# A change to a kernel

A Trainium2 kernel in raw Bass. Each change is traced through the code before it is run; then its result is given, and at the end why.

## The inputs

From the reference program:

~~~python
D_MODEL = 1024
BATCH = 1
SEQ = 2048
DEPTH = 1
DEC_BATCH = 8
DEC_SEQ = 8
PAST_LEN = 4096
PAGE_SIZE = 128
RET_HEADS = 4
RET_DK = 128
RET_DV = 128
RET_WIDTH = RET_HEADS * RET_DV
RET_CHUNK = 128
MLA_HEADS = 8
MLA_NOPE = 64
MLA_ROPE = 32
MLA_V = 64
MLA_WIDTH = MLA_HEADS * MLA_V
Q_LORA = 384
KV_LORA = 256
Q_BLOCK = 128
ROPE_BASE = 10000.0
EPS = 1e-6
N_IN = 2 * RET_HEADS * RET_DK + 2 * RET_WIDTH + Q_LORA + KV_LORA + MLA_ROPE + MLA_WIDTH + 2 * D_MODEL
kernel_name = 'retention_mla_gated_hybrid_step'
_drawn_inputs = setup_inputs
def setup_inputs(seed: int = 0) -> dict:
    key = jax.random.key(seed)
    ks = jax.random.split(key, 20)
    f32 = jnp.float32
    n_pages = PAST_LEN // PAGE_SIZE
    n_pool = (5 * DEC_BATCH * n_pages) // 4
    def nrm(k, shape, scale):
        return jax.random.normal(k, shape, f32) * scale
    x_prompt = nrm(ks[0], (BATCH, SEQ, D_MODEL), 1.0)
    x_sample = nrm(ks[1], (DEC_BATCH, DEC_SEQ, D_MODEL), 1.0)
    cache_kv_latent = nrm(ks[2], (DEPTH, n_pool, PAGE_SIZE, KV_LORA), 1.0)
    cache_k_rope = nrm(ks[3], (DEPTH, n_pool, PAGE_SIZE, MLA_ROPE), 1.0)
    state_retention = nrm(ks[4], (DEPTH, DEC_BATCH, RET_HEADS, RET_DK, RET_DV), 0.5)
    page_table = jax.random.permutation(ks[5], n_pool)[:DEC_BATCH * n_pages].reshape(DEC_BATCH, n_pages).astype(jnp.int32)
    norm_gain = 1.0 + nrm(ks[6], (DEPTH, D_MODEL), 0.02)
    w_in = nrm(ks[7], (DEPTH, D_MODEL, N_IN), D_MODEL ** -0.5)
    q_norm_gain = 1.0 + nrm(ks[8], (DEPTH, Q_LORA), 0.02)
    kv_norm_gain = 1.0 + nrm(ks[9], (DEPTH, KV_LORA), 0.02)
    w_uq = nrm(ks[10], (DEPTH, Q_LORA, MLA_HEADS * (MLA_NOPE + MLA_ROPE)), Q_LORA ** -0.5)
    w_uk = nrm(ks[11], (DEPTH, KV_LORA, MLA_HEADS, MLA_NOPE), KV_LORA ** -0.5)
    w_uv = nrm(ks[12], (DEPTH, KV_LORA, MLA_HEADS, MLA_V), KV_LORA ** -0.5)
    w_branch_ret = nrm(ks[13], (DEPTH, RET_WIDTH, D_MODEL), RET_WIDTH ** -0.5)
    w_branch_mla = nrm(ks[14], (DEPTH, MLA_WIDTH, D_MODEL), MLA_WIDTH ** -0.5)
    w_out = nrm(ks[15], (DEPTH, D_MODEL, D_MODEL), D_MODEL ** -0.5)
    final_norm_gain = 1.0 + nrm(ks[16], (D_MODEL,), 0.02)
    return {'x_prompt': x_prompt, 'x_sample': x_sample,
            'cache_kv_latent': cache_kv_latent, 'cache_k_rope': cache_k_rope,
            'state_retention': state_retention, 'page_table': page_table,
            'norm_gain': norm_gain, 'w_in': w_in, 'q_norm_gain': q_norm_gain,
            'kv_norm_gain': kv_norm_gain, 'w_uq': w_uq, 'w_uk': w_uk, 'w_uv': w_uv,
            'w_branch_ret': w_branch_ret, 'w_branch_mla': w_branch_mla, 'w_out': w_out,
            'final_norm_gain': final_norm_gain}
def setup_inputs(seed=0):
    import zlib
    import numpy as np
    out = dict(_drawn_inputs(seed))
    spreads = {}
    factors = {'cache_kv_latent': 7.208,
     'cache_k_rope': 8.0,
     'q_norm_gain': 8.0,
     'kv_norm_gain': 2.719,
     'final_norm_gain': 2.86}
    for name, (base, spread) in spreads.items():
        noise = np.random.default_rng([zlib.crc32(name.encode()), seed]).standard_normal(out[name].shape)
        drawn = base * np.exp(spread * noise) if base else spread * noise
        out[name] = __import__('jax').numpy.asarray(drawn.astype(out[name].dtype))
    for name, factor in factors.items():
        out[name] = (out[name] * factor).astype(out[name].dtype)
    return out
~~~

## The kernel

This version passes the check below. Parts that the changes do not touch are left out, as marked.

~~~python
import math
from contextlib import ExitStack
import numpy as np
import concourse.bass as bass
from concourse import mybir
F32 = mybir.dt.float32
F32R = mybir.dt.float32r
I32 = mybir.dt.int32
ALU = mybir.AluOpType
ACT = mybir.ActivationFunctionType
AX = mybir.AxisListType
ds = bass.ds
P = 128
D_MODEL, SEQ, DEC_B, DEC_T, PAST = 1024, 2048, 8, 8, 4096
# ... lines 15 to 84 left out
def front(nc, T):
# ... lines 86 to 119 left out
    with ExitStack() as ctx:
# ... lines 121 to 183 left out
        (first, consts, memset, halves, squared, squared_v, mean, rs, scaled, turned, h_his, h_los, w_his, w_los, z_mm, sig, z_v, z_a,
         p_in, p_hi, p_lo, pe_up) = (sem("a_" + x) for x in (
# ... lines 186 to 192 left out
        S = {x: sem("m_" + x) for x in names}
# ... lines 194 to 431 left out
        def _(g_):
# ... lines 433 to 446 left out
            def tile(e, k):
# ... lines 448 to 457 left out
                elif k == -2:
# ... lines 459 to 462 left out
                    g_.tensor_tensor(qk_lo[:, :, 0:w], zqk, qk_hi[:, :, 0:w].bitcast(F32), ALU.subtract).then_inc(S["qkl"], 1)
                elif k == -1:
                    done(g_, "cgh", e)
                    g_.tensor_tensor(cg_lo[:, :, 0:w], zcq, cg_hi[:, :, 0:w].bitcast(F32), ALU.subtract).then_inc(S["cgl"], 1)
# ... lines 467 to 474 left out
                elif k == (2 if sample else 3):
                    done(g_, "ah", e)
                    g_.tensor_tensor(a_lo[0:w, :, 0:w], am[0:w, :, 0:w], a_hi[0:w, :, 0:w].bitcast(F32), ALU.subtract).then_inc(S["al"], 1)
# ... lines 478 to 481 left out
                elif k == 7 and not sample:
                    done(g_, "sh", e)
                    g_.tensor_tensor(st_lo[:], st[:], st_hi[:].bitcast(F32), ALU.subtract).then_inc(S["sl"], 1)
                elif k == (29 if sample else 8):
                    done(g_, "roh", e)
                    g_.tensor_tensor(ro_lo[:, :, 0:w], zg[:, :, 0:w], ro_hi[:, :, 0:w].bitcast(F32), ALU.subtract).then_inc(S["rol"], 1)
# ... lines 488 to 510 left out
        def _(a):
# ... lines 512 to 521 left out
            def high_h(s, k):
                a.wait_ge(turned, NKT * s + min(s, 1) + k + 1)
                a.activation(h_hi[:, k, 0:ST], bk[:, turn_bank(s, k), :], ACT.Copy, scale=gain[:, k:k + 1]).then_inc(h_his, 1)
            def high_w(i):
# ... lines 526 to 530 left out
                a.activation(w_hi[:, i % 2, :, 0:m], w_raw[:, i % 2, :, 0:m], ACT.Copy).then_inc(w_his, 1)
# ... lines 532 to 536 left out
            def evict(s, c, b):
# ... lines 538 to 540 left out
                if c == PE_TILE:
                    a.wait_ge(z_mm, q + 1)
                    a.wait_ge(squared, 4 * s + 3)
                    a.activation(sg[0:m, b, 0:n], bk[m:2 * m, q % 3, 0:n], ACT.Copy).then_inc(pe_up, 1)
# ... lines 545 to 558 left out
            def copy(out, src, name):
                a.activation(out, src, ACT.Copy).then_inc(S[name], 1)
# ... lines 561 to 564 left out
            def tile(e, k):
# ... lines 566 to 589 left out
                elif k == 1:
# ... lines 591 to 595 left out
                    if sample:
                        for h in range(RH):
                            i = a.activation(kt_hi[0:w, h], grid(B4)[0:w, h], ACT.Copy, scale=GAMMA[h] ** DEC_T)
# ... lines 599 to 604 left out
                    for x in range(2):
                        i = a.activation(qs[0:w, 4 * x:4 * x + 4], bk[0:w, B2 + x, 0:4 * QD].rearrange("p (h d) -> p h d", d=QD),
                                         ACT.Copy, scale=rstd[0:w, 1:2])
# ... lines 608 to 622 left out
                if k == 3 and not sample:
# ... lines 624 to 628 left out
                    a.activation(pe_hi[:], bk[0:ROPE, B1, KL:KL + P], ACT.Copy)
                    copy(ct_hi[:, :, n % 2], bk[:, B1, 0:KL].rearrange("p (c t) -> p c t", c=KC), "cth")
                elif k == 5:
# ... lines 632 to 639 left out
                    for x in range(2):
                        out = qd_hi[0:NOPE] if sample else qt_hi[0:QD]
                        rows = slice(0, NOPE if sample else QD)
                        i = a.activation(out[:, 4 * x:4 * x + 4], bk[rows, B2 + x, 0:4 * w].rearrange("p (h t) -> p h t", t=w), ACT.Copy)
                        if sample:
                            i = a.activation(by_seq(qd_hi)[:, 4 * x:4 * x + 4], turned_rows(x), ACT.Copy)
# ... lines 646 to 656 left out
                elif k == 7 and not sample:
                    done(a, "hr", e)
                    for h in range(RH):
                        i = a.activation(os[:, h], os[:, h], ACT.Copy, scale=hr[:, h:h + 1])
                    i.then_inc(S["on"], 1)
                    if n % 2:
                        done(a, "kn", e)
                        a.activation(kn_hi[0], pairs(B2), ACT.Copy)
# ... lines 665 to 674 left out
                if sample:
                    if k >= 6 and k % 2 == 0 and (k - 6) // 2 < UNITS:
# ... lines 677 to 681 left out
                        a.activation(ss_hi, state[j % 2], ACT.Copy).then_inc(s_high, 1)
# ... lines 683 to 696 left out
            for k in range(NKT):
                a.wait_ge(turned, NKT + 1)
                a.activation(h_hi[:, k, ST:ST + NS], bk[:, 3, k * NS:(k + 1) * NS], ACT.Copy, scale=gain[:, k:k + 1]).then_inc(h_his, 1)
            load_w(2)
            for g in range(LAST):
# ... lines 702 to 709 left out
                if k is not None:
# ... lines 711 to 713 left out
                    a.activation(PIECES[k][0], piece_raw(k), ACT.Copy, scale=q_gain[:, k:k + 1] if k < QC else 1.0).then_inc(p_hi, 1)
# ... lines 715 to 718 left out
                if g == LQ + 14:
                    a.wait_ge(lq_in, 16)
                    done(a, "o", LQ_TILE - 1)
                    a.activation(ukt_hi, ukt_raw, ACT.Copy).then_inc(lq_hi, 1)
                for c in range(KC):
                    if g == LQ + 22 + 2 * c:
                        a.wait_ge(lq_made, KC)
                        a.wait_ge(st_q, 32 * LQ_TILE)
                        a.activation(ql[c][:, :, 0:NS].rearrange("p b (h t) -> p h b t", h=NH),
                                     bk[:, B0 + c].rearrange("p (h b t) -> p h b t", h=NH, b=DEC_B), ACT.Copy).then_inc(lq_oh, 1)
# ... lines 729 to 732 left out
        def _(v):
# ... lines 734 to 752 left out
            def low_h(s, k):
                v.wait_ge(h_his, NKT * s + NKT * min(s, 1) + k + 1)
                v.scalar_tensor_tensor(h_lo[:, k, 0:ST], bk[:, turn_bank(s, k), :], gain[:, k:k + 1], h_hi[:, k, 0:ST].bitcast(F32),
                                       ALU.mult, ALU.subtract).then_inc(h_los, 1)
            def low_w(i):
# ... lines 758 to 760 left out
                v.tensor_tensor(low, w_raw[:, i % 2, :, 0:m], w_hi[:, i % 2, :, 0:m].bitcast(F32),
                                ALU.subtract).then_inc(w_los, 1)
# ... lines 763 to 780 left out
            def low(out, src, hi, name):
                v.tensor_tensor(out, src, hi.bitcast(F32), ALU.subtract).then_inc(S[name], 1)
# ... lines 783 to 786 left out
            def tile(e, k):
# ... lines 788 to 801 left out
                elif k == 0:
# ... lines 803 to 817 left out
                    v.tensor_tensor(ke[0:w, 0:16], ka[0:w, 0:16], kb[0:w, 16:32], ALU.subtract)
# ... lines 819 to 821 left out
                elif k == 1:
                    done(v, "kth", e)
                    if sample:
                        for h in range(RH):
                            i = v.scalar_tensor_tensor(kt_lo[0:w, h], grid(B4)[0:w, h], GAMMA[h] ** DEC_T, kt_hi[0:w, h].bitcast(F32),
                                                       ALU.mult, ALU.subtract)
# ... lines 828 to 838 left out
                    v.tensor_tensor(x[:, :, 0, :], ra[0:w, :, 0, :], rb[0:w, :, 1, :], ALU.subtract)
# ... lines 840 to 849 left out
                elif k == 3 and not sample:
                    done(v, "cth", e)
                    v.tensor_tensor(pe_lo[:], bk[0:ROPE, B1, KL:KL + P], pe_hi[:].bitcast(F32), ALU.subtract)
# ... lines 853 to 863 left out
                elif k == 5:
# ... lines 865 to 867 left out
                    for x in range(2):
                        i = v.tensor_tensor(out[:, 4 * x:4 * x + 4], bk[rows, B2 + x, 0:4 * w].rearrange("p (h t) -> p h t", t=w),
                                            hi[:, 4 * x:4 * x + 4].bitcast(F32), ALU.subtract)
                        if sample:
                            i = v.tensor_tensor(by_seq(qd_lo)[:, 4 * x:4 * x + 4], turned_rows(x),
                                                by_seq(qd_hi)[:, 4 * x:4 * x + 4].bitcast(F32), ALU.subtract)
# ... lines 874 to 883 left out
                elif k == 7 and not sample:
                    if n % 2:
                        done(v, "knh", e)
                        done(v, "red", e)
                        v.tensor_tensor(kn_lo[0], pairs(B2), kn_hi[0].bitcast(F32), ALU.subtract)
# ... lines 889 to 895 left out
                if sample:
                    if k >= 6 and k % 2 == 0 and (k - 6) // 2 < UNITS:
                        j = (k - 6) // 2
                        v.wait_ge(s_high, j + 1)
                        v.tensor_tensor(ss_lo, state[j % 2], ss_hi.bitcast(F32), ALU.subtract).then_inc(s_low, 1)
# ... lines 901 to 936 left out
            for k in range(NKT):
                v.wait_ge(h_his, 2 * NKT)
                v.scalar_tensor_tensor(h_lo[:, k, ST:ST + NS], bk[:, 3, k * NS:(k + 1) * NS], gain[:, k:k + 1],
                                       h_hi[:, k, ST:ST + NS].bitcast(F32), ALU.mult, ALU.subtract).then_inc(h_los, 1)
            for g in range(LAST):
# ... lines 942 to 949 left out
                if k is not None:
# ... lines 951 to 953 left out
                    v.scalar_tensor_tensor(PIECES[k][1], piece_raw(k), q_gain[:, k:k + 1] if k < QC else 1.0, PIECES[k][0].bitcast(F32),
                                           ALU.mult, ALU.subtract).then_inc(p_lo, 1)
# ... lines 956 to 962 left out
                if g == LQ + 15:
                    v.wait_ge(lq_hi, 1)
                    v.tensor_tensor(ukt_lo, ukt_raw, ukt_hi.bitcast(F32), ALU.subtract).then_inc(lq_lo, 1)
                for c in range(KC):
                    if g == LQ + 23 + 2 * c:
                        v.wait_ge(lq_oh, c + 1)
                        v.tensor_tensor(ql[c][:, :, NS:2 * NS].rearrange("p b (h t) -> p h b t", h=NH),
                                        bk[:, B0 + c].rearrange("p (h b t) -> p h b t", h=NH, b=DEC_B),
                                        ql[c][:, :, 0:NS].rearrange("p b (h t) -> p h b t", h=NH).bitcast(F32),
                                        ALU.subtract).then_inc(lq_ol, 1)
# ... lines 973 to 1188 left out
def attend_paged(nc, T, ident, head, uv, ol):
# ... lines 1190 to 1192 left out
    with ExitStack() as ctx:
# ... lines 1194 to 1217 left out
        S = {x: sem("p_" + x) for x in groups + units + seqs + thirds}
# ... lines 1219 to 1295 left out
        def _(g):
# ... lines 1297 to 1309 left out
            def values_low(b, u, j):
# ... lines 1311 to 1317 left out
                g.tensor_tensor(nat[t % 3][1][0:rows, 0:n], src, nat[t % 3][0][0:rows, 0:n].bitcast(F32), ALU.subtract).then_inc(S["nl"], 1)
# ... lines 1319 to 1330 left out
        def _(a):
            a.wait_ge(consts, 48)
            def keys_high(b, u, j):
# ... lines 1334 to 1338 left out
                a.activation(rt[s][:, 0:rw], bk[:, 2, 0:rw], ACT.Copy, scale=flip[:, 0:1]).then_inc(S["lth"], 1)
                for c in range(2):
                    third(a, "tq", b, j, 1 + c)
                    a.activation(lt[s][0][:, c, 0:w], bk[:, c, 0:w], ACT.Copy).then_inc(S["lth"], 1)
# ... lines 1343 to 1353 left out
            def probs_high(b, u, m):
# ... lines 1355 to 1358 left out
                if m + 1 < NU:
                    a.activation(pt[s][:, :, :, 0:NS].rearrange("p g k q -> p k g q"),
                                 bk[:, 5].rearrange("p (k g q) -> p k g q", k=G, g=2), ACT.Copy).then_inc(S["pth"], 1)
                else:
                    a.activation(pt[s][0:DEC_T, 0, 0, 0:NS], bk[0:DEC_T, 5, 0:NS], ACT.Copy).then_inc(S["pth"], 1)
            def values_high(b, u, j):
                third(a, "tq", b, j, 2)
                grp(a, "pv", b, j - 3)
                a.activation(nat[j % 3][0][:], lat[:, u, j * G:(j + 1) * G], ACT.Copy).then_inc(S["nha"], 1)
            def low_rows(b, u, j):
# ... lines 1369 to 1372 left out
                a.activation(low_q[:, s, 0:w], bk[64:128, 3 + s, 0:w], ACT.Copy).then_inc(S["low"], 1)
            keys_high(0, 0, 0)
            for t in range(N + LAG + 2):
# ... lines 1376 to 1378 left out
                if b == DEC_B - 2:
                    a.wait_ge(uv_in, 16)
                    a.activation(uv[:, 0], uv_raw, ACT.Copy).then_inc(uv_high, 1)
                if b is not None:
                    grp(a, "pv", b, NG)
                    seq(a, "of", b - 1)
                    a.activation(oc[:], bk[:, 6, 0:KL], ACT.Copy).then_inc(S["oc"], 1)
# ... lines 1386 to 1395 left out
        def _(v):
# ... lines 1397 to 1399 left out
            def keys_low(b, u, j):
# ... lines 1401 to 1406 left out
                for c in range(2):
                    third(v, "lth", b, j, 1 + c)
                    v.tensor_tensor(lt[s][1][:, c, 0:w], bk[:, c, 0:w], lt[s][0][:, c, 0:w].bitcast(F32), ALU.subtract).then_inc(S["ltl"], 1)
# ... lines 1410 to 1416 left out
            def probs_low(b, u, m):
                s = side(u, m)
                unit(v, "pth", b, m)
                if m + 1 < NU:
                    low, high = (pt[s][:, :, :, e * NS:e * NS + NS].rearrange("p g k q -> p k g q") for e in (1, 0))
                    v.tensor_tensor(low, bk[:, 5].rearrange("p (k g q) -> p k g q", k=G, g=2), high.bitcast(F32),
                                    ALU.subtract).then_inc(S["ptl"], 1)
                else:
                    v.tensor_tensor(pt[s][0:DEC_T, 0, 0, NS:2 * NS], bk[0:DEC_T, 5, 0:NS], pt[s][0:DEC_T, 0, 0, 0:NS].bitcast(F32),
                                    ALU.subtract).then_inc(S["ptl"], 1)
# ... lines 1427 to 1464 left out
            def result(b):
                seq(v, "of", b)
                seq(v, "fin", b - 1)
                if b == DEC_B - 1:
                    v.wait_ge(uv_high, 1)
                    v.tensor_tensor(uv[:, 1], uv_raw, uv[:, 0].bitcast(F32), ALU.subtract).then_inc(uv_low, 1)
# ... lines 1471 to 1479 left out
                v.tensor_tensor(low, own[:], high.bitcast(F32), ALU.subtract).then_inc(S["fin"], 1)
# ... lines 1481 to 1581 left out
def attend(nc, T, early, ident, head, vt0, w_raw, uv, ol):
# ... lines 1583 to 1587 left out
    with ExitStack() as ctx:
# ... lines 1589 to 1606 left out
        S = {x: sem("t_" + x) for x in CR}
        zin = [sem(f"t_zin{u}") for u in range(2)]
        vin, ready = [sem(f"t_vin{u}") for u in range(2)], sem("t_ready")
        gate_in, made, gated, ao_h, ao_l, ao_st, ro_in, first_in, joined, opened = (sem("t_" + x) for x in "gate_in made gated ao_h ao_l ao_st ro_in first_in joined opened".split())
# ... lines 1611 to 1682 left out
        def _(g):
# ... lines 1684 to 1691 left out
            def split(i):
# ... lines 1693 to 1696 left out
                g.tensor_tensor(w[1], w_raw[:], w[0].bitcast(F32), ALU.subtract).then_inc(w_low, 1)
# ... lines 1698 to 1714 left out
        def _(a):
            def step(r, g, first, mid, last):
                def high(j):
# ... lines 1718 to 1721 left out
                    a.activation(pt[:, c % 4, 0:n, 0], bk[:, 5 + c % 2, 0:n * P].rearrange("p (m q) -> p m q", q=P),
                                 ACT.Copy).then_inc(S["hi"], 1)
# ... lines 1724 to 1740 left out
                def out_copy():
# ... lines 1742 to 1745 left out
                    a.activation(ot[:, n % 2], bk[:, 7].rearrange("p (e x q) -> p e x q", e=2, x=2)[:, :, 1], ACT.Copy).then_inc(S["oc"], 1)
# ... lines 1747 to 1763 left out
            def sample_gate():
                a.wait_ge(gated, 2)
                a.activation(ao_hi.bitcast(F32R), ao, ACT.Copy).then_inc(ao_h, 1)
# ... lines 1767 to 1769 left out
        def _(v):
            def step(r, g, first, mid, last):
                def low(j):
# ... lines 1773 to 1775 left out
                    v.tensor_tensor(pt[:, c % 4, 0:n, 1], bk[:, 5 + c % 2, 0:n * P].rearrange("p (m q) -> p m q", q=P),
                                    pt[:, c % 4, 0:n, 0].bitcast(F32), ALU.subtract).then_inc(S["lo"], 1)
# ... lines 1778 to 1823 left out
            def sample_gate():
                v.wait_ge(gate_in, 16)
                v.wait_ge(made, 1)
                for e in range(2):
                    r = slice(VD * e, VD * e + VD)
                    v.tensor_tensor(ao[r], bk[r, 7].rearrange("p (a e t) -> p a e t", a=NH // 2, e=2)[:, :, e], gm[r], ALU.mult).then_inc(gated, 1)
                v.wait_ge(ao_h, 1)
                v.tensor_tensor(ao_lo.bitcast(F32R), ao, ao_hi, ALU.subtract).then_inc(ao_l, 1)
# ... lines 1832 to 1838 left out
        def _(p):
# ... lines 1840 to 1845 left out
            def step(r, g, first, mid, last):
# ... lines 1847 to 1858 left out
                def turn(j):
                    c = NGR * g + j
                    group_done(p, "ex", r, g, j)
                    group_done(p, "lo", r, g, j - 2)
                    for m in range(groups(g)[j][4]):
                        i = p.transpose(bk[:, 5 + c % 2, m * P:(m + 1) * P], prob[:, g % 2, j, m * P:(m + 1) * P], ident[:])
                    i.then_inc(S["tp"], 1)
                def values(g, j):
                    u = g % PAIR // HS
                    c = NGR * g + j
                    _, e, t, k0, n = groups(g)[j]
                    group_done(p, "lo", r, g, j)
                    if j == 0:
                        step_done(p, "ad", r, g - 1)
                        if r == 0 and g == 0:
                            p.wait_ge(gated, 2)
                        if g % HS == 0:
                            p.wait_ge(vin[u], 16 * (r + g // PAIR + 1))
                    for m in range(n):
                        i = p.matmul(bk[:, 7, 2 * P * e:2 * P * (e + 1)], vt[u][:, k0 + m], pt[:, c % 4, m].rearrange("p x q -> p (x q)"),
                                     start=(k0 + m == 0), stop=(k0 + m == t))
                    if j == NGR - 1:
                        i.then_inc(S["pv"], 1)
                if first:
                    scores(0)
                    scores(1)
                if mid:
                    turn(0)
                    turn(1)
                if first:
                    scores(2)
                if last:
                    values(g - 1, 3)
                    values(g - 1, 4)
                if mid:
                    turn(2)
                if first:
                    scores(3)
                    scores(4)
                if mid:
                    turn(3)
                    values(g, 0)
                    turn(4)
                    values(g, 1)
                    values(g, 2)
                if mid and not first:
                    p.wait_ge(added, 1)
                    p.transpose(bk[:, 0, 0:P], den[:], ident[:]).then_inc(flipped, 1)
            over(p, step, sample_gate)
def merge(nc, T, wr, wm, wo_hi, ro0, gm):
    W = 2 * P
    WL = W + NS
    DC = D_MODEL // P
    FC = 4
    NB = SEQ // W
    with ExitStack() as ctx:
        sb, ps, sem = kit(nc, ctx)
        def pair(name, shape):
            return sb(name + "_hi", shape, F32R), sb(name + "_lo", shape, F32R)
        fgain = sb("y_fgain", [P, D_MODEL])
        half = sb("y_half", [P, 1])
        wo_hi[0].append(sb("y_wo", [P, 2 * D_MODEL], F32R))
        wo = [[t[:].rearrange("p (a n) -> p a n", a=2) for t in x] for x in wo_hi]
        xs = sb("y_x", [P, 2, 2, D_MODEL])
        ro_hi, ro_lo = pair("y_ro", [P, FC, WL])
        oa = sb("y_oa", [P, FC, W])
        ao_hi, ao_lo = pair("y_ao", [P, FC, WL])
        scale, oa_l = ao_lo[:, :, 0:W].bitcast(F32), ao_hi[:, :, 0:W].bitcast(F32)
        mg, mm = sb("y_mg", [P, 2, 2, WL]), sb("y_mm", [P, 2, 2, WL])
        junk = mm[:].rearrange("p a e t -> p (a e t)")[:, 0:D_MODEL]
        m_hi, m_lo = pair("y_m", [P, DC, WL])
        ss, ms, rstd = sb("y_ss", [P, 1]), sb("y_ms", [P, 1]), sb("y_rstd", [P, 1])
        bk = ps("y_bank", [P, 8, 512])
        per = dict(whole=1, opened=1, gated=1, aoh=1, aol=1, br=DC, mul=DC, add=DC, mh=DC, ml=DC, y=4, res=4, sq=2, mean=2, rs=2, fin=2)
        CR = {k: 2 * n for k, n in per.items()}
        S = {k: sem("y_" + k) for k in per}
        gained, wh, wl, halved = (sem("y_" + x) for x in "gained wh wl halved".split())
        wload = [sem(f"y_wl{x}") for x in range(2)]
        main_in, x_in, x_dec = sem("y_main"), [sem(f"y_x_in{x}") for x in range(2)], sem("y_x_dec")
        main_dec = sem("y_main_dec")
# ... lines 1939 to 1945 stand in the diff
            return WL if n == NB - 1 else W
        def cols(n):
            return slice(n * W, n * W + width(n))
        def tiles(n):
            out = [(0, P, xs[:, n % 2, 0]), (1, P, xs[:, n % 2, 1])]
            if n == NB - 1:
                out.append((2, NS, xs[0:NS, 1 - n % 2, 0]))
            return out
        def bank(n, k):
            return 2 + k % 4 if n else (k + 6) % 8
        def branch_bank(n, k, e):
            if n == NB - 1:
                return bk[:, 2 + 2 * (k % 2) + e, 0:WL]
            return bk[:, bank(n, k), e * W:(e + 1) * W]
        def branch_banks(n, k):
            if n == NB - 1:
                return bk[:, 2 + 2 * (k % 2):4 + 2 * (k % 2), 0:WL]
            return bk[:, bank(n, k)].rearrange("p (e t) -> p e t", e=2)
        @block.sync
        def _(sp):
            for k in per:
                sp.sem_inc(S[k], CR[k])
            def weights(i):
                c = 2 * i
                src = "w_out"
                sp.dma_start(xs[:, i % 2], T[src][c * P:(c + 2) * P, :].rearrange("(a p) n -> p a n", p=P)).then_inc(wload[i % 2], 16)
            def main(n):
                c = cols(n)
                w = width(n)
                if n:
                    at(sp, "br", n - 1, DC - 1)
                for x, t in enumerate((ro_hi, ro_lo) if n else ()):
                    sp.dma_start(t[:, :, 0:w].bitcast(F32), T["ROT"][x, :, c].rearrange("(k p) t -> p k t", p=P)).then_inc(main_in, 16)
                p0 = slice(n * W, n * W + W)
                parts = T["OAP"].rearrange("(k e) (x v) t -> x e v k t", e=2, x=2)
                for x, dst in enumerate((oa[:], oa_l) if n else ()):
                    for e in range(2):
                        sp.dma_start(dst[VD * e:VD * e + VD], parts[x, e, :, :, p0]).then_inc(main_in, 16)
                for e in range(2):
                    each = T["RINV"].rearrange("(k e) t -> e k t", e=2)[e:e + 1, :, p0]
                    sp.dma_start(scale[VD * e:VD * e + VD], each.to_broadcast([VD, FC, W])).then_inc(main_in, 16)
                if n:
                    sp.dma_start(gm, T["zT"][GM0:MG0, p0].rearrange("(k p) t -> p k t", p=P)).then_inc(main_in, 16)
                if w == WL:
                    for x, t in enumerate((ao_hi, ao_lo)):
                        sp.dma_start(t[:, :, W:WL].bitcast(F32), T["AOT"][x].rearrange("(k p) t -> p k t", p=P)).then_inc(main_dec, 16)
            def load_x(n):
                u = n % 2
                if n >= 2:
                    sp.wait_ge(stored[u], 32 * (n // 2))
                sp.dma_start(xs[:, u], T["x_prompt"][n * W:(n + 1) * W, :].rearrange("(a p) d -> p a d", p=P)).then_inc(x_in[u], 16)
            def load(n):
                c = cols(n)
                if n:
                    load_x(n)
                for k in range(DC):
                    if k >= 2 or n:
                        at(sp, "mul", n, k - 2)
                    for e in range(2):
                        rows = MG0 + e * D_MODEL + k * P
                        sp.dma_start(mg[:, k % 2, e, 0:width(n)], T["zT"][rows:rows + P, c]).then_inc(mg_in[k % 2], 16)
                    if n == 0 and k < 2:
                        weights(2 + k)
                if n == 0:
                    sp.dma_start(fgain[:], T["final_norm_gain"].to_broadcast([P, D_MODEL])).then_inc(gained, 16)
                    sp.wait_ge(wl, 2)
                    load_x(0)
                if n < NB - 1:
                    main(n + 1)
                else:
                    sp.wait_ge(stored[1 - n % 2], 32 * (n // 2 + 1))
                    sp.dma_start(xs[0:NS, 1 - n % 2, 0], T["x_sample"]).then_inc(x_dec, 16)
            main(0)
            for n in range(NB):
                load(n)
        @block.gpsimd
        def _(g):
            g.memset(half[:], -0.5).then_inc(halved, 1)
            g.wait_ge(halved, 1)
            for n in range(NB):
                w = width(n)
                for k in range(DC):
                    at(g, "mul", n, k)
                    m = mm[:, k % 2, 0, 0:w]
                    g.tensor_tensor(m, m, mm[:, k % 2, 1, 0:w], ALU.add).then_inc(S["add"], 1)
                    at(g, "mh", n, k)
                    g.tensor_tensor(m_lo[:, k, 0:w], m, m_hi[:, k, 0:w].bitcast(F32), ALU.subtract).then_inc(S["ml"], 1)
                for a, p, _ in tiles(n):
                    at(g, "mean", n, a)
                    g.tensor_tensor(rstd[0:p, :], ms[0:p, :], half[0:p, :], ALU.pow).then_inc(S["rs"], 1)
        @block.scalar
        def _(a_):
            def gated(n):
# ... lines 2039 to 2055 stand in the diff
                    a_.wait_ge(S["sq"], 2 * n + (a + CR["sq"]))
                    a_.activation(junk[0:p], x, ACT.Square,
                                  accum_out=ss[0:p, :]).then_inc(S["sq"], 1)
                    at(a_, "fin", n, a)
                    if a < 2:
                        a_.dma_start(T["y_p"][n * W + a * P:n * W + (a + 1) * P, :], x).then_inc(stored[u], 16)
                    else:
                        a_.dma_start(T["y_s"], x).then_inc(stored[1 - u], 16)
                    if a == 0 and n + 1 < NB:
                        gated(n + 1)
            a_.wait_ge(stored[0], 16 * NB + 16)
            a_.wait_ge(stored[1], 16 * NB)
        @block.vector
        def _(v):
            def gated(n):
                v.wait_ge(main_in, 144 * n + 32)
                at(v, "aol", n - 1)
                if n:
                    v.tensor_tensor(oa[:], oa[:], oa_l, ALU.add).then_inc(S["whole"], 1)
                    at(v, "whole", n - 1)
                    v.tensor_tensor(gm, oa[:], gm, ALU.mult).then_inc(S["opened"], 1)
                    at(v, "opened", n - 1)
                v.tensor_tensor(gm, gm, scale, ALU.mult).then_inc(S["gated"], 1)
# ... lines 2079 to 2084 stand in the diff
                    v.wait_ge(mg_in[k % 2], 128 * n + 32 * (k // 2 + 1))
# ... lines 2086 to 2095 stand in the diff
                        v.wait_ge(x_dec, 16)
                    for e in range(2):
                        at(v, "y", n, 2 * a + e)
                        half_x = x[:, e * 512:(e + 1) * 512]
                        v.tensor_tensor(half_x, half_x, bk[0:p, 6 + e], ALU.add).then_inc(S["res"], 1)
                    at(v, "sq", n, a)
                    v.wait_ge(S["rs"], 2 * n + (a + CR["rs"]))
                    v.tensor_scalar(ms[0:p, :], ss[0:p, :], 1.0 / D_MODEL, EPS, ALU.mult, ALU.add).then_inc(S["mean"], 1)
                    at(v, "rs", n, a)
                    v.wait_ge(gained, 16)
                    v.scalar_tensor_tensor(x, x, rstd[0:p, :], fgain[0:p, :], ALU.mult, ALU.mult).then_inc(S["fin"], 1)
                    if a == 0 and n + 1 < NB:
                        gated(n + 1)
        @block.tensor
        def _(pe):
            for n in range(NB):
                w = width(n)
                if n:
                    pe.wait_ge(main_in, 144 * n + 32)
                if w == WL:
                    pe.wait_ge(main_dec, 32)
                def branch(k, e):
                    wt = wm if e else wr
                    hi, lo = (ao_hi, ao_lo) if e else (ro_hi, ro_lo) if n else (ro0[:, 0], ro0[:, 1])
                    d = slice(k * P, (k + 1) * P)
                    for c in range(FC):
                        i = three(pe, branch_bank(n, k, e), wt[0][:, c, d], wt[1][:, c, d],
                                  hi[:, c, 0:w], lo[:, c, 0:w], c == 0, c == FC - 1)
                    return i
                ahead = 0 if n else DC
                for k in range(ahead):
                    branch(k, 0)
                for k in range(DC):
                    if k >= ahead:
                        at(pe, "mul", n, k - (2 if w == WL else 4))
                        branch(k, 0)
                    if k == 0:
                        at(pe, "aol", n)
                    branch(k, 1).then_inc(S["br"], 1)
                if n == 0:
                    at(pe, "mul", 0, 1)
                for a, p, _ in tiles(n):
                    t = slice(a * P, a * P + p)
                    for e in range(2):
                        pe.wait_ge(S["res"], 4 * n + (2 * a + e - 2 + 1 + CR["res"]))
                        for k in range(DC):
                            if n == 0 and a == 0 and e == 0 and k in (4, 6):
                                pe.wait_ge(wl, k // 2 - 1)
                            if a == 0 and e == 0:
                                at(pe, "ml", n, k)
                            i = three(pe, bk[0:p, 6 + e], m_hi[:, k, t], m_lo[:, k, t], wo[0][k // 2][:, k % 2, e * 512:(e + 1) * 512],
                                      wo[1][k // 2][:, k % 2, e * 512:(e + 1) * 512], k == 0, k == DC - 1)
                        i.then_inc(S["y"], 1)
def hybrid_step(nc, T):
    for name, shape in (("zT", (N_IN, NT)), ("PE", (2, ROPE, SEQ)), ("QT", (NH, 2, QD, SEQ)), ("QS", (2, NOPE, NH, NS)), ("QL", (DEC_B, P, 2, P)), ("QR", (ROPE, 2, DEC_B * NS)),
                        ("KT", (NH, 2, NOPE, SEQ)), ("VS", (SEQ, NH, 2 * VD)), ("ROT", (2, RH * RD, NT)),
                        ("OAP", (NH, 2 * VD, SEQ)), ("RINV", (NH, SEQ)), ("AOT", (2, NH * VD, NS)), ("LAT", (DEC_B, PAST, KL)), ("PEK", (DEC_B, PAST, ROPE))):
        T[name] = nc.dram_tensor("between_" + name, shape, F32).ap()
    front(nc, T)
    with ExitStack() as ctx:
        sb, _, _ = kit(nc, ctx)
        def pair(name, shape):
            return sb(name + "_hi", shape, F32R), sb(name + "_lo", shape, F32R)
        ident = sb("k_ident", [P, P])
        head = [sb("k_" + x, [P, SEQ], F32R) for x in "kt_hi kt_lo qt_hi qt_lo".split()]
        uv, ol = sb("k_uv", [P, 2, 2, NH * VD], F32R), sb("k_ol", [P, 2, 2, NH, NS], F32R)
        attend_paged(nc, T, ident, head, uv, ol)
        vt0, w_raw = sb("k_vt", [P, SEQ], F32R), sb("k_raw", [P, 1, D_MODEL])
        wr, wm = pair("y_wr", [P, 4, D_MODEL]), pair("y_wm", [P, 4, D_MODEL])
        out = [[head[2 * i + x][:].rearrange("p (a n) -> p a n", a=2) for i in range(2)] for x in range(2)]
        early = [([t[:, c:c + 1] for t in w], src, c) for w, src in ((wr, "w_ret"), (wm, "w_mla")) for c in range(4)]
        early += [([out[x][c // 2][:, c % 2:c % 2 + 1] for x in range(2)], "w_out", c) for c in range(4)]
        attend(nc, T, early, ident, head, vt0, w_raw, uv, ol)
        uv_flat, ol_flat = uv[:].rearrange("p x c n -> p (x c n)"), ol[:].rearrange("p x c h t -> p (x c h t)")
        merge(nc, T, wr, wm, [[head[0], head[2], vt0], [head[1], head[3], uv_flat, ol_flat]],
              ol_flat.rearrange("p (x k t) -> p x k t", x=2, k=4), w_raw[:, 0].rearrange("p (k t) -> p k t", k=4))
OUTS = (("y_p", (SEQ, D_MODEL), (1, SEQ, D_MODEL)), ("y_s", (NS, D_MODEL), (DEC_B, DEC_T, D_MODEL)),
        ("lat_p", (SEQ, KL), (1, 1, SEQ, KL)), ("pe_p", (SEQ, ROPE), (1, 1, SEQ, ROPE)),
        ("st_p", (RH, RD, RD), (1, 1, RH, RD, RD)),
        ("lat_s", (NS, KL), (1, DEC_B, DEC_T, KL)), ("pe_s", (NS, ROPE), (1, DEC_B, DEC_T, ROPE)),
# ... lines 2176 to 2203 left out
~~~

## The check

Each version is built for the chip and then run in the instruction-level simulator with its race detector on. The run must end, and the outputs must be finite and agree with the reference within bounds. A version can fail by a data race, a semaphore race, a deadlock, NaN or inf, wrong values, a read of memory that it has not written, or a refusal by the build. The simulator fills memory that was never written with NaN and refuses most reads of bytes that still belong to an earlier tile.

## Change 1, to the kernel above

~~~diff
--- before.py
+++ after.py
@@ -1939,7 +1939,6 @@
         mg_in = [sem(f"y_mg_in{x}") for x in range(2)]
         stored = [sem(f"y_st{x}") for x in range(2)]
         block = ctx.enter_context(nc.Block())
-        split_at = {1: 2, 3: 3}
         def at(eng, name, n, k=0):
             eng.wait_ge(S[name], per[name] * n + (k + 1 + CR[name]))
         def width(n):
@@ -2039,17 +2038,17 @@
                 at(a_, "gated", n)
                 at(a_, "br", n - 1, DC - 1)
                 a_.activation(ao_hi[:, :, 0:W], gm, ACT.Copy).then_inc(S["aoh"], 1)
-            gated(0)
+            for i in (2, 3):
+                a_.wait_ge(wload[i % 2], 16)
+                a_.activation(wo[0][i], xs[:, i % 2], ACT.Copy).then_inc(wh, 1)
+                if i == 2:
+                    gated(0)
             for n in range(NB):
                 w, u = width(n), n % 2
                 for k in range(DC):
                     at(a_, "add", n, k)
                     at(a_, "y", n - 1, 3)
                     a_.activation(m_hi[:, k, 0:w], mm[:, k % 2, 0, 0:w], ACT.Copy).then_inc(S["mh"], 1)
-                    if n == 0 and k in split_at:
-                        i = split_at[k]
-                        a_.wait_ge(wload[i % 2], 16)
-                        a_.activation(wo[0][i], xs[:, i % 2], ACT.Copy).then_inc(wh, 1)
                 for a, p, x in tiles(n):
                     at(a_, "res", n, 2 * a + 1)
                     at(a_, "ml", n, DC - 1)
@@ -2079,6 +2078,9 @@
                 at(v, "aoh", n)
                 v.tensor_tensor(ao_lo[:, :, 0:W], gm, ao_hi[:, :, 0:W].bitcast(F32), ALU.subtract).then_inc(S["aol"], 1)
             gated(0)
+            for i in (2, 3):
+                v.wait_ge(wh, i - 1)
+                v.tensor_tensor(wo[1][i], xs[:, i % 2], wo[0][i].bitcast(F32), ALU.subtract).then_inc(wl, 1)
             for n in range(NB):
                 w, u = width(n), n % 2
                 for k in range(DC):
@@ -2086,10 +2088,6 @@
                     at(v, "br", n, k)
                     at(v, "ml", n, k - 2)
                     v.tensor_tensor(mm[:, k % 2, :, 0:w], branch_banks(n, k), mg[:, k % 2, :, 0:w], ALU.mult).then_inc(S["mul"], 1)
-                    if n == 0 and k in split_at:
-                        i = split_at[k]
-                        v.wait_ge(wh, i - 1)
-                        v.tensor_tensor(wo[1][i], xs[:, i % 2], wo[0][i].bitcast(F32), ALU.subtract).then_inc(wl, 1)
                 v.wait_ge(x_in[u], 16 * (n // 2) + 16)
                 for a, p, x in tiles(n):
                     if a == 2:
~~~

### Trace

1. The diff, hunk by hunk.
 - Hunk 1 drops `split_at = {1: 2, 3: 3}`.
 - Hunk 2 (scalar) replaces `gated(0)` with a loop over i = 2, 3. Each trip waits `wload[i % 2]`, copies `xs[:, i % 2]` into `wo[0][i]` and increments `wh`. `gated(0)` runs between the two trips, and the split at k = 1, 3 is removed.
 - Hunk 3 (vector) adds a loop after `gated(0)`. It waits `wh` ≥ 1, 2, writes `wo[1][i] = xs[:, i % 2] - wo[0][i]` and increments `wl`.
 - Hunk 4 (vector) removes the same subtraction from k = 1, 3 of n = 0, where it stood after `mul`.

2. Name left over: `split_at` was used only in the two removed `if` blocks that are printed. Both are gone, so no NameError shows.

3. Which memory do `wo[0][2]`, `wo[0][3]`, `wo[1][2]` and `wo[1][3]` stand on? The call passes `[[head[0], head[2], vt0], [head[1], head[3], uv_flat, ol_flat]]`, and `wo_hi[0].append(sb("y_wo", ...))` adds a fourth high tile. So:
 - `wo[0][2]` = `vt0`
 - `wo[0][3]` = `y_wo`
 - `wo[1][2]` = `uv_flat`
 - `wo[1][3]` = `ol_flat`
 
 Each is 2 × 1024 = 2048 fp32 words per partition. `ol` is [P, 2, 2, 8, 64], and 2·2·8·64 = 2048 words, so `wo[1][3]` covers all of it.

4. Who else uses these tiles inside `merge`? The next argument, `ro0`, is `ol_flat.rearrange("p (x k t) -> p x k t", x=2, k=4)`, which gives t = 256 = W. `ro0` and `wo[1][3]` are therefore the same 8192 bytes of each partition. The last argument, `gm`, is `w_raw`, which no `wo` tile touches. `vt0` and `uv_flat` have no other printed reader in `merge`, and `y_wo` is fresh.

5. Deadlock question: does the early loop wait on something that waits on it?
 - Sync runs `main(0)`: two `scale` DMAs (the `if n` parts are skipped), so `main_in` reaches 32.
 - Then in `load(0)`, k = 0: two `mg` DMAs, then `weights(2)`. k = 1: two `mg` DMAs, then `weights(3)`. The first `at(sp, "mul", 0, 0)` wait comes only at k = 2.
 - Scalar, i = 2: `wload[0]` ≥ 16 is met by `weights(2)`. In `gated(0)`, `at gated 0` needs 0 + 1 + 2 = 3.
 - Vector's `gated(0)`: `main_in` ≥ 32, and `aol` at n = -1 needs -1 + 1 + 2 = 2, met by the initial `sem_inc`. It multiplies and `gated` reaches 3. Scalar writes `ao_hi`, vector writes `ao_lo`, `aol` = 3.
 - Scalar, i = 3: `wload[1]` ≥ 16, `wh` = 2. Vector: `wh` ≥ 1 and ≥ 2, `wl` = 2.
 - Vector then reaches mul(0, 0), with `br` ≥ 17. PE gives that after `aol`.
 
 No cycle exists.

6. `xs` reuse: `load_x(0)` overwrites `xs[:, 0]` after `sp.wait_ge(wl, 2)`, so both vector reads of `xs` and, through `wh`, both scalar reads are over. `load_x(1)` into `xs[:, 1]` comes later on the same queue's program. The tensor side still has `pe.wait_ge(wl, k // 2 - 1)`: 1 at k = 4 and 2 at k = 6, before `wo[..][2]` and `wo[..][3]` are read. The low half implies the high half, because vector waited `wh`. These reads stay covered.

7. Operand legality: the added instructions are the removed ones moved. ScalarE copies SBUF to SBUF, and VectorE takes two SBUF inputs that both start at partition 0. Within vector, `wo[0][i]` arrives from scalar under a semaphore. `ao_lo` has no overlap with `wo`.

8. Which waits left with the removed vector block? At k = 3 the write of `wo[1][3]` used to follow `at(v, "br", n, k)` with n = 0, and already at k = 0 that wait is `br` ≥ 0 + 1 + 16 = 17. What did that prove? On PE for n = 0, `ahead = DC = 8`, so `for k in range(ahead): branch(k, 0)` issues every k of branch 0 first. Each takes `(ro0[:, 0], ro0[:, 1])` as `hi, lo`. Only afterwards does `branch(0, 1).then_inc(S["br"], 1)` run. The Trainium skill's TensorE page states that MATMULs start and complete in program order, so `br` = 17 meant every read of `ro0` had finished. That was the guard on `ol_flat`.

9. Is any substitute present in the new place? The vector write of `wo[1][3]` waits `wh` ≥ 2, and its predecessors are:
 - `wh` = 2 comes from scalar's copy of i = 3, which waited `wload[1]` (a sync DMA issued with no PE wait before it).
 - Scalar's `gated(0)` has `at(a_, "br", -1, 7)` = 8·(-1) + 8 + 16 = 16. The initial `sp.sem_inc(S[k], CR[k])` of 16 meets it, so it proves nothing about PE.
 - Vector's `gated(0)` waits only `main_in`, `aol` at -1 and `aoh` at 0. None is incremented by PE in this block.
 
 Could PE instead be ordered the other way, as a reader of the new value? For n = 0 PE has no wait before the `ahead` loop: `if n:` and `w == WL` are both false. Its reads of `ro0` start at block entry and have no edge to the vector write.

10. Size of the window: 8 values of k × 4 of c, each a `three(...)` group over 256 columns. The body of `three` is left out, but every group receives both `ro0` halves. The vector write needs a 1 MiB weight DMA, a copy and a subtraction first, so in simulated time it may fall during or after the reads. Either way no semaphore path joins the two, and the absence of order does not depend on timing. If the write came early, the retention branch would multiply `w_out` residues instead of its activations.

11. Remaining places. `wo[1][2]` = `uv_flat` and `wo[0][2]` = `vt0` were last used in `attend`. The writes now come earlier in the same block, and their previous readers are in another `nc.Block()`. Some of the lines that close `attend` are left out, but `branch` does not touch these two tiles. `y_wo` is written only by scalar. The loader of `ro0` (`ro_in`) is likewise left out, and PE reads it without a wait here, unchanged.

12. Weighing: no deadlock, no unmet count, no illegal operand. One fault stands on every schedule: vector's write of `wo[1][3]` (`ol_flat`) is unordered against PE's n = 0 reads of `ro0`, the same bytes. With the race detector on, it should be reported as a data race before any comparison of values.

Verdict before the run: it fails with a data race (chance of passing: 4 in 100).

### Result

The version failed with a data race.

~~~text
RaceCondition: Single-core race (core 0)
WRITE(k_ol) without proper synchronization with prior op READ(k_ol) which is PE instruction #12043, but this WRITE is only synchronized with PE instructions through #11956.
Prior Instruction I-32706 :  PE Matmult out=[dt.float32@y_bank_set+2560:[[4096, 128], [1, 256]]] in=[dt.float32r@k_ol_set:[[2048, 128], [1, 256]], dt.float32r@y_wr_lo_set+896:[[4096, 128], [1, 128]]] start_tensor_calc=False stop_tensor_calc=False tile_size=(128, 128) tile_position=(0, 0) 
Current Instruction I-32119 : DVE TensorTensor wait:S[y_wh]>=2 out=[dt.float32r@k_ol_set:[[2048, 128], [1, 2048]]] in=[dt.float32@y_x_set+2048:[[4096, 128], [1, 2048]], dt.float32@y_wo_set:[[2048, 128], [1, 2048]]] op=AluOpType.subtract  update:S[y_wl]++1
~~~

## Trying a fix

Steps 8 and 9 found this: the DVE write waits only `y_wh` >= 2, and PE #12043, reading `k_ol`, lies past #11956. A repair can restore `br` >= 17 before `wo[1][3]`; `wo[1][2]` and both high tiles need no such wait.

~~~diff
--- before.py
+++ after.py
@@ -2081,4 +2081,6 @@
             for i in (2, 3):
                 v.wait_ge(wh, i - 1)
+                if i == 3:
+                    at(v, "br", 0)
                 v.tensor_tensor(wo[1][i], xs[:, i % 2], wo[0][i].bitcast(F32), ALU.subtract).then_inc(wl, 1)
             for n in range(NB):
~~~

The first `br` increment follows all n = 0 reads of `ro0`, so 17 orders the overwrite after them. The new risk is a deadlock, but PE needs only `aol` = 3 for that increment, and vector's `gated(0)` gives it before the loop. No count or space changes. A hidden race on the earlier `vt0` or `uv_flat` writes remains possible, since parts of the end of `attend` are left out; a pass is much likelier. Chance of passing: 93 in 100.

The patched version passed the check.

The run confirms that with `at(v, "br", 0)` no race is left at `wo[1][3]`; the patched version was not run on a chip. The patch cures the fault. It gives up that one subtraction's overlap with branch 0; the early `wo[1][2]` write and both early Scalar copies stay, and the pass bears out that they need no such wait. The subtraction could instead follow `mul` at k = 0 of n = 0.

## Why change 1 failed

A write over another engine's operand needs a semaphore path from that engine's last read. Before the change, `at(v, "br", n, k)` ahead of the subtraction supplied it.

A chip is exposed too: the Trainium skill's architecture overview states that engines run in parallel and calls unsynchronised access to the same memory a real hazard. An early write would give wrong retention products; whether it lands early there is not run.

The trace in hindsight. The forecast was right. Step 8 decided it, by asking what `br` ≥ 17 had proved before the move; step 9 then showed that nothing replaced it. Step 10 left open when the write lands; the message settles that no order exists, not the time. Step 11 rested partly on the left-out lines closing `attend`. The patched version bears it out in the check for `vt0` and for `uv_flat`, both still written before the k loops without a `br` wait of n = 0.

To carry over. When a write moves earlier, list the waits that it used to follow, and for each alias of its destination (here `ol_flat` as both `wo[1][3]` and `ro0`) check that some remaining wait, directly or through a chain of waits, still proves that the readers of the old value on other engines are done.
